# A change to a kernel

A Trainium2 kernel in raw Bass. Each change is traced through the code before it is run; then its result is given, and at the end why.

## The inputs

From the reference program:

~~~python
D_MODEL = 1024
BATCH = 1
SEQ = 256
DEPTH = 1
DEC_BATCH = 8
DEC_SEQ = 8
PAST_LEN = 2048
PAGE_SIZE = 128
HEAD_DIM = 64
MIX_WIDTH = D_MODEL
CONV_CH = MIX_WIDTH // 4
CONV_K = 31
NSA_HEADS = MIX_WIDTH // 2 // HEAD_DIM
NSA_KV_HEADS = max(1, NSA_HEADS // 4)
GQA_GROUP = NSA_HEADS // NSA_KV_HEADS
CMP_BLOCK = 64
SEL_BLOCK = 64
N_SEL = 16
WINDOW = 512
Q_BLOCK = 64
FORCE_SCORE = 1e4
RET_HEADS = MIX_WIDTH // 4 // HEAD_DIM
RET_CHUNK = 128
N_EXPERTS = 32
TOP_K = 4
D_FF = D_MODEL
SWIGLU_LIMIT = 7.0
SWIGLU_ALPHA = 1.702
MOE_BLOCK = 128
PLE_DIM = 256
DEEPNORM_ALPHA = (2 * DEPTH) ** 0.25
DEEPNORM_BETA = (8 * DEPTH) ** -0.25
LN_EPS = 1e-5
NEG_INF = -1e30
TINY = 1e-30
COL_CONV = 2 * CONV_CH
COL_Q = NSA_HEADS * HEAD_DIM
COL_KV = 6 * NSA_KV_HEADS * HEAD_DIM
COL_GATE = 3 * NSA_HEADS
COL_RET = 4 * RET_HEADS * HEAD_DIM
IN_COLS = COL_CONV + COL_Q + COL_KV + COL_GATE + COL_RET
kernel_name = 'hybrid_conv_nsa_retention_moe_decoder_step'
~~~

The reference program's inputs, by name, type and shape:

~~~text
x_prompt: float32 [1, 256, 1024]
x_sample: float32 [8, 8, 1024]
p_prompt: float32 [1, 1, 256, 256]
p_sample: float32 [1, 8, 8, 256]
cache_nsa_kv: float32 [1, 160, 128, 4, 2, 64]
cache_win_kv: float32 [1, 8, 512, 2, 2, 64]
state_ret: float32 [1, 8, 4, 64, 64]
state_conv: float32 [1, 8, 30, 256]
page_table: int32 [8, 16]
w_in: float32 [1, 1024, 2840]
w_out: float32 [1, 1024, 1024]
conv_w: float32 [1, 31, 256]
conv_b: float32 [1, 256]
conv_ln_g: float32 [1, 256]
conv_ln_b: float32 [1, 256]
ret_norm_g: float32 [1, 256]
ln1_g: float32 [1, 1024]
ln1_b: float32 [1, 1024]
w_router: float32 [1, 1024, 32]
b_router: float32 [1, 32]
w_up: float32 [1, 32, 1024, 2048]
b_up: float32 [1, 32, 2048]
w_down: float32 [1, 32, 1024, 1024]
b_down: float32 [1, 32, 1024]
w_ple: float32 [1, 256, 1024]
w_plg: float32 [1, 1024, 1024]
ln2_g: float32 [1, 1024]
ln2_b: float32 [1, 1024]
~~~

## The kernel

This version passes the check below. Parts that the changes do not touch are left out, as marked.

~~~python
import math
F = 4
D, NPR, NB, TS = 1024, 256, 8, 8
NSM = NB * TS
NT = NPR + NSM
KT = D // 128
HD, HEADS, KV, GQ = 64, 8, 2, 4
PAST, PAGE = 2048, 128
NPG = PAST // PAGE
WIN = 512
RH, CC, CK = 4, 256, 31
NE, TOPK, FF, PLE = 32, 4, 1024, 256
CAP = 128
ROUNDS = -(-NT // CAP)
ENTRY = 16
HALF = CAP // 2
ALPHA = 2 ** 0.25
EPS, TINY, NEG = 1e-5, 1e-30, -1e30
LIMIT, SALPHA = 7.0, 1.702
MT = [128, 128, 64]
# ... lines 21 to 26 stand in the diff
                 tabcmp=32, pick=4 * 128, headmask=24)
    late = dict(distp=384, distcmp=2 * 4, dmask=RH * 128, dmask_s=RH * 64, qdec=2 * 128, qmask=2 * NB * 64)
    out, ends = {}, []
    for group in (sizes, late):
        at = 0
        for k, n in group.items():
            out[k] = (at, n)
            at += n
        ends.append(at)
# ... lines 36 to 39 left out
def constants():
    import numpy as np
    lay, n, n_late, late = const_layout()
    early, retention = np.zeros((128, n), np.float32), np.zeros((128, n_late), np.float32)
# ... lines 44 to 61 left out
    ds = q[None, :] - q[:, None]
# ... lines 63 to 89 left out
    d0, d1 = p[:, None] - k0, 128 + p[:, None] - k1
    put("distp", np.concatenate([np.where(d0 >= 0, d0, far), np.where(d1 >= 0, d1, far)], 1))
    ce = (np.arange(4) + 1) * 64 - 1
    dc = np.arange(256)[:, None] - ce[None, :]
    dc = np.where(dc >= 0, dc, far)
# ... lines 95 to 101 stand in the diff
    for p in range(4):
        out += [("pt", p, 0)] + ([("oT", p - 1)] if p else []) + [("pt", p, q) for q in range(1, 6)]
        if p < 3:
            out += [("sw", p + 1, c) for c in range(6)] + [("sc", p + 1)]
        out += [("o", p)]
# ... lines 107 to 128 left out
def build(nc, A, O):
# ... lines 130 to 134 left out
    MUL, ADD, SUB, MAXOP = ALU.mult, ALU.add, ALU.subtract, ALU.max
    JOB = jobs()
    LAY, NCONST, NLATE, LATE = const_layout()
    TE, VE, SE, GE = nc.tensor, nc.vector, nc.scalar, nc.gpsimd
    ctx = ExitStack()
    with ctx:
        def sem(name):
            return ctx.enter_context(nc.semaphore(name))
        def many(name, n):
            return [sem(f"{name}{k}") for k in range(n)]
        SLOT = 2048
        YCOLS = 2 * D + 3 * 128
        SIZE = 52960 - 8 * SLOT - YCOLS
        early_part = ctx.enter_context(nc.sbuf_tensor("early", [128, 8 * SLOT], f32))
        y_part = ctx.enter_context(nc.sbuf_tensor("y_part", [128, YCOLS], f32))
        arena = ctx.enter_context(nc.sbuf_tensor("arena", [128, SIZE], f32))
        page_ids = ctx.enter_context(nc.sbuf_tensor("page_ids", [1, NB * NPG], i32))
# ... lines 152 to 156 left out
        conv_w = ctx.enter_context(nc.sbuf_tensor("conv_w", [128, 2, CK + 1], f32))
        psum = ctx.enter_context(nc.psum_tensor("psum", [128, 8, 512], f32))
        def split(a, dims):
            if len(dims) == 1:
                return a
            names = "abcd"[:len(dims)]
            return a.rearrange(f"p ({' '.join(names)}) -> p {' '.join(names)}",
                               **{x: d for x, d in zip(names, dims)})
        class Cut:
            def __init__(self, at, end, of=None):
                self.at, self.end, self.of = at, end, arena if of is None else of
            def take(self, *dims):
                a = self.of[:, self.at:self.at + math.prod(dims)]
                self.at += math.prod(dims)
                assert self.at <= self.end, (dims, self.at, self.end)
                return split(a, dims)
        U0 = 4 * SLOT
        C0 = U0 + NTILE * NT
# ... lines 175 to 178 left out
        slots01, slots23 = Cut(0, U0).take(2, NPG, 2, 128), ec0.take(2, NPG, 2, 128)
        cmp_slot = ec0.take(2, NPG, 2, 128)
        sel_slot = [slots01[:, 0], slots01[:, 1], slots23[:, 0], slots23[:, 1], cmp_slot[:, 0], cmp_slot[:, 1],
                    slots01[:, 0], slots01[:, 1]]
        w_out = Cut(0, U0).take(KT, D)
        w_plg = Cut(0, 4 * SLOT, early_part).take(KT, D)
        w_ple = Cut(4 * SLOT, 5 * SLOT, early_part).take(2, D)
        late_sb = early_part[:, 5 * SLOT:5 * SLOT + NLATE]
        assert NLATE <= 2 * SLOT
        retc = Cut(7 * SLOT, 8 * SLOT, early_part)
        s_in, q_wide = retc.take(2, NB, 64), retc.take(2, NB, 64)
        uT = Cut(U0, C0).take(NTILE, NT)
        early_sb = arena[:, C0:C0 + NCONST]
        def const(name, *dims):
            o, n = LAY[name]
            return split((late_sb if name in LATE else early_sb)[:, o:o + n], dims or (n,))
        ident, ones = const("ident"), const("ones")
# ... lines 196 to 201 stand in the diff
        hT = mixT
        xc = Cut(X0, SIZE)
        w_in = Cut(X0 + 3 * 1024, SIZE).take(4, KT, 128)
        win = xc.take(4, 2, 512)
        PT = xc.take(22, 128)
        assert xc.at <= X0 + 3072 + 4096
        xc.at = X0 + 3072 + 4096
        convP, convS, convY = xc.take(2, CK - 1 + NPR), xc.take(2, NB, CK - 1 + TS), xc.take(2, NT)
        vecs = xc.take(3, CC)
        cm, vcr = xc.take(NB, 2, 32), xc.take(2, 128)
        pc2 = Cut(X0, X0 + 3072 + 4096)
# ... lines 213 to 215 left out
        v_wide = Cut(X0, X0 + 2048).take(RH, NB, 64)
        sm = xc
        cmp_p = sm.take(2, 4)
        pcm, pgc, score, score2, score3 = sm.take(32), sm.take(32), sm.take(40), sm.take(40), sm.take(40)
        selb, st = sm.take(32), sm.take(32)
        gsig, gs, gtmp = sm.take(3, 24), sm.take(4, 3), split(PT[:, 0, 0:96], (4, 24))
# ... lines 222 to 225 left out
        stats, mv, rstd = er.take(4, 6), er.take(4, 2), er.take(4)
        su = Cut(U0 + 11 * NT, C0)
        S, Qbd, Vnew, o_rows = su.take(2688), su.take(NB, 64), su.take(2, 128), su.take(128)
        fac_pair = er.take(4, 2)
        ru = Cut(U0 + 11 * NT, C0)
# ... lines 231 to 238 stand in the diff
        ec = Cut(X0, SIZE)
        wr, br, hu, pT, xg = ec.take(KT, NE), ec.take(2, NE), ec.take(2 * FF), ec.take(2, NT), ec.take(D)
        gg, uu = ec.take(8, CAP), ec.take(8, CAP)
        bup = ec.take(NE, 16)
        NI = ROUNDS * NE
# ... lines 244 to 253 left out
        hidden = split(hu, (2, FF))
# ... lines 255 to 282 left out
        const_in, late_in, x_in, ids_in = sem("const_in"), sem("late_in"), sem("x_in"), sem("ids_in")
        w_in_here, cmp_here, sel_here = many("w_in_here", 4), many("cmp_here", 2), many("sel_here", NB)
        odd_here = many("odd_here", 2)
        batch_means = sem("batch_means")
        conv_in, vec_in, wout_in, plg_in, ple_in = sem("conv_in"), sem("vec_in"), sem("wout_in"), sem("plg_in"), sem("ple_in")
        sin_in, xrow_in, ln1_in, ln2_in, moe_in = sem("sin_in"), sem("xrow_in"), sem("ln1_in"), sem("ln2_in"), sem("moe_in")
        vnew_in = sem("vnew_in")
        conv_e, conv_ready = sem("conv_e"), sem("conv_ready")
        gsig_ready, qbd_ready = sem("gsig_ready"), sem("qbd_ready")
        means_ready, cmp_max, cmp_exp, pcm_ready = sem("means_ready"), sem("cmp_max"), sem("cmp_exp"), sem("pcm_ready")
        pgc_ready = sem("pgc_ready")
        s_max, s_exp = sem("s_max"), sem("s_exp")
        pmean_ready, pc_max, pc_exp, pc_ready = sem("pmean_ready"), sem("pc_max"), sem("pc_exp"), sem("pc_ready")
        p_max, p_exp, p_fac, p_scaled = sem("p_max"), sem("p_exp"), sem("p_fac"), sem("p_scaled")
        kd_ready, qd_ready, rets_ready = sem("kd_ready"), sem("qd_ready"), sem("rets_ready")
        ret_e, ret_done, convn_in, conv_sig, mix_ready = sem("ret_e"), sem("ret_done"), sem("convn_in"), sem("conv_sig"), sem("mix_ready")
        states_ready = sem("states_ready")
        h_ready, top_ready, top_exp, sig_e = sem("h_ready"), sem("top_ready"), sem("top_exp"), sem("sig_e")
        mask_ready, G_ready, items_ready, rank_ready = sem("mask_ready"), sem("G_ready"), sem("items_ready"), sem("rank_ready")
        w_here, up_used, down_used = many("w_here", 12), sem("up_used"), sem("down_used")
        h_stored, slots_clear, entries_in, flat_ready = sem("h_stored"), sem("slots_clear"), sem("entries_in"), sem("flat_ready")
        slots_full, xg_clear, xg_here = sem("slots_full"), sem("xg_clear"), sem("xg_here")
        x_turned, x_ready = sem("x_turned"), sem("x_ready")
        hu_ready, hu_turned, turned_read, g_ready, e_ready, act_ready = sem("hu_ready"), sem("hu_turned"), sem("turned_read"), sem("g_ready"), sem("e_ready"), sem("act_ready")
        gates_ready = sem("gates_ready")
        listed_ready = sem("listed_ready")
        slots_here, low_ready, out_full, out_read = sem("slots_here"), sem("low_ready"), sem("out_full"), sem("out_read")
        wo_shifted = sem("wo_shifted")
        sum_ready, square_ready, var2_ready, std2_ready, y_mean = sem("sum_ready"), sem("square_ready"), sem("var2_ready"), sem("std2_ready"), sem("y_mean")
# ... lines 312 to 318 stand in the diff
            return psum[:, bank(job), :]
        def full(eng, job):
            eng.wait_ge(bank_full[bank(job)], JOB[job] // 8 + 1)
        def freed(eng, job):
            eng.wait_ge(bank_free[bank(job)], JOB[job] // 8 + 1)
# ... lines 324 to 326 left out
        def steps(eng, s, start=0):
            n = [0]
            def seen(ins):
                n[0] += 1
                ins.then_inc(s, 1)
# ... lines 332 to 338 stand in the diff
            regs = [eng.alloc_register(f"page{n}") for n in range(4)]
            def page_loads(b, dst, part, here):
                with eng.Fori(0, NPG // 4) as k:
                    eng.load(regs, page_ids[0:1, bass.ds(k * 4 + b * NPG, 4)])
                    pages = [eng.snap(reg, min_val=0, max_val=A["pages"].shape[0] - 1) for reg in regs]
                    for n, page in enumerate(pages):
                        eng.dma_start(dst[:, bass.ds(k * 1024 + n * 256, 256)],
# ... lines 346 to 382 stand in the diff
            sel_load(page_loads, 6)
            full(sp, ("o", 1))
# ... lines 385 to 390 stand in the diff
            sp.dma_start(w_ple, A["w_ple"]).then_inc(ple_in, 16)
            full(sp, ("o", 3))
            sp.dma_start(w_out, A["w_out"]).then_inc(wout_in, 16)
            full(sp, ("po", 1, 3))
            sp.dma_start(pT, A["pT"]).then_inc(ple_in, 16)
            freed(sp, ("rS_s", 1))
            sp.dma_start(acc[:, 0:2], A["x_rows"][0:256].rearrange("(m p) d -> p m d", p=128)).then_inc(xrow_in, 16)
            sp.dma_start(acc[0:64, 2], A["x_rows"][256:320]).then_inc(xrow_in, 16)
            up = A["w_up"].rearrange("e (k p) n -> e k p n", p=128)
            down = A["w_down"].rearrange("e (k a p) n -> e k p a n", p=128, a=2)
            def load_up(e, k):
                src = up[e, k] if isinstance(e, int) else up[bass.ds(e, 1), k].rearrange("e p n -> (e p) n")
                sp.dma_start(chunk_in[k], src).then_inc(w_here[k], 16)
            def load_down(e, c):
                dst = chunk_in[8 + c].rearrange("p (a n) -> p a n", a=2)
                src = down[e, c] if isinstance(e, int) else down[bass.ds(e, 1), c].rearrange("e p a n -> (e p) a n")
                sp.dma_start(dst, src).then_inc(w_here[8 + c], 16)
            sp.wait_ge(rows_out, 16 * 13)
            sp.wait_ge(conv_out, 48)
            full(sp, ("mx", 2))
            sp.dma_start(ln, A["ln"][:, 0:2]).then_inc(ln1_in, 16)
            sp.dma_start(wr, A["w_router"]).then_inc(moe_in, 16)
            sp.dma_start(br, A["b_router"]).then_inc(moe_in, 16)
            sp.dma_start(bup, A["b_up"]).then_inc(moe_in, 16)
            for n in range(3):
                sp.dma_start(bdn[n * NE:(n + 1) * NE, :], A["b_down"]).then_inc(moe_in, 16)
            sp.dma_start(entries, A["entries"]).then_inc(entries_in, 16)
# ... lines 418 to 431 left out
            sp.dma_start(ln2, A["ln"][:, 2:4]).then_inc(ln2_in, 16)
# ... lines 433 to 460 left out
        def _(pe):
            def mm(out, lhsT, rhs, start, stop):
                return TE.matmul(out, lhsT, rhs, start=start, stop=stop, skip_group_check=True)
            def turn(out, in_):
                return TE.transpose(out, in_, ident[0:in_.shape[0], 0:in_.shape[0]])
            def close(ins, job):
                ins.then_inc(bank_full[bank(job)], 1)
# ... lines 468 to 479 stand in the diff
                freed(pe, ("proj", j))
            for m in range(3):
                for what, tiles in (("rowsA", (TCK, TCV, TSK, TSV)), ("rowsB", (TWK, TWV, TGATE)),
                                    ("rowsC", (TRV, TRV + 1, TRG, TRG + 1)), ("rowsD", (TRK, TRK + 1))):
                    job = (what, m)
                    open_bank(pe, job)
                    for n, t in enumerate(tiles):
                        K = 24 if t == TGATE else 128
                        last = turn(ps(job)[0:MT[m], n * 128:n * 128 + K], uT[0:K, t, tok(m)])
# ... lines 489 to 491 left out
            for p in range(4):
                last = mm(ps(("gates",))[:, 24 * p:24 * p + 24], const("pick", 4, 128)[0:64, p], gsig[0:64, 2], True, True)
# ... lines 494 to 496 left out
            def sample_cmp(p):
                job = ("sc", p)
                open_bank(pe, job)
                pe.wait_ge(batch_means, 2 * p + 2)
# ... lines 501 to 514 left out
            def sample_scores(p):
                for c in range(6):
                    job = ("sw", p, c)
                    open_bank(pe, job)
                    for b2 in range(2):
                        b = 2 * p + b2
                        pe.wait_ge(sel_here[b], 16 if b in (5, 7) else 16 * (NPG + 1))
                        if b in (5, 7):
                            pe.wait_ge(odd_here[b // 2 - 2], 16 * NPG)
# ... lines 524 to 536 left out
            def part_of_output(p, values, begin, end):
                for n in range(begin, end):
                    v, rows, t = values[n]
# ... lines 540 to 663 left out
            for c in range(3):
# ... lines 665 to 682 left out
                for hp in range(2):
                    for z in range(2):
                        hh = 2 * hp + z
                        last = mm(ps(("ro", c, z))[0:M, hh * 64:hh * 64 + 64], attT[0:M, hh, 0:M], rvR[0:M, c, hh * 64:hh * 64 + 64], True, c != 1)
                        if hp and c != 1:
                            close(last, ("ro", c, z))
                    if c == 1:
                        for z in range(2):
                            hh = 2 * hp + z
                            last = mm(ps(("ro", c, z))[0:M, hh * 64:hh * 64 + 64], q_dec[head(hh), hh // 2], S1[head(hh), hh // 2], False, True)
                            if hp:
                                close(last, ("ro", c, z))
                if c < 2:
                    job = ("rS", c)
                    open_bank(pe, job)
                    pe.wait_ge(kd_ready, c + 1)
                    for hh in range(RH):
                        last = mm(ps(job)[head(hh), (hh // 2) * 64:(hh // 2) * 64 + 64], kd[:, hh * 64:hh * 64 + 64],
# ... lines 701 to 707 stand in the diff
                    last = turn(ps(job)[0:MT[c], k * 128:k * 128 + 128], convY[:, k, tok(c)])
                close(last, job)
            for z in range(2):
                open_bank(pe, ("ri", z))
            for hp in range(2):
                for b in range(NB):
                    for z in range(2):
                        job, hh = ("ri", z), 2 * hp + z
                        last = mm(ps(job)[0:64, hh * 64:hh * 64 + 64], q_wide[head(hh), hh // 2, b],
                                  s_in[head(hh), hh // 2, b], b == 0, b == NB - 1)
                        if hp and b == NB - 1:
                            close(last, job)
            for hp in range(2):
                job = ("rS_s", hp)
                open_bank(pe, job)
                for hh in (2 * hp, 2 * hp + 1):
                    last = mm(ps(job)[head(hh), :], kd[0:64, hh * 64:hh * 64 + 64], v_wide[0:64, hh], True, True)
# ... lines 725 to 733 left out
            for m in range(3):
# ... lines 735 to 737 left out
                for k in range(4):
                    src = (convR if k < 2 else retR)[0:MT[m], m, (k % 2) * 128:(k % 2) * 128 + 128]
# ... lines 740 to 823 left out
            for m in range(3):
                for c in range(2):
                    job, at = ("bd", m, c), NE * ((2 * m + c) % 3)
# ... lines 827 to 887 left out
            def item(i, begin, end):
                here = is_many(i)
# ... lines 890 to 929 left out
            def last_rows(r):
# ... lines 931 to 933 left out
                here = is_many(i)
# ... lines 935 to 965 left out
            n_items = pe.value_load(items_i[0:1, 0:1], min_val=NE, max_val=NI)
# ... lines 967 to 972 left out
        def _(act):
            seen = steps(act, act_step)
            def root(n, v):
                act.wait_ge(var_ready, n + 1)
                SE.activation(v, v, ACT.Sqrt).then_inc(std_ready, 1)
            def take(job, *pairs):
                full(act, job)
# ... lines 980 to 1003 stand in the diff
                take(("rowsB", m), (kvR[0:M, m, 4:6], b[0:M, 0:256].rearrange("p (a b) -> p a b", a=2)),
                     (gateR[0:M, m], b[0:M, 256:280]))
                freed(act, ("rowsB", m))
                SE.activation(gsig[0:M, m], gateR[0:M, m], ACT.Sigmoid).then_inc(gsig_ready, 1)
                take(("rowsD", m), (rkR[0:M, m], ps(("rowsD", m))[0:M, 0:256]))
            freed(act, ("rowsA", 2))
            full(act, ("rowsD", 2))
            act.wait_ge(conv_ready, 1)
            act.dma_start(Vnew[0:64, 0], kvR[0:64, 2, 5]).then_inc(vnew_in, 16)
            act.dma_start(Vnew[64:128, 1], kvR[0:64, 2, 3]).then_inc(vnew_in, 16)
            def exp_s(p, n):
                a, b = ((0, 576), (576, 2688))[n]
# ... lines 1016 to 1041 stand in the diff
            SE.activation(pcs, pcs, ACT.Exp).then_inc(pc_exp, 1)
            def soften(m):
                Kq = 128 * (m // 8 + 1)
                for b2 in range(2):
                    act.wait_ge(p_max, 2 * m + b2 + 1)
                    SE.activation(Sp[:, m % 4, b2, 0:Kq], Sp[:, m % 4, b2, 0:Kq], ACT.Exp, bias=nmxp[:, m % 4, b2:b2 + 1],
                                  accum_out=sump[:, m % 4, b2:b2 + 1]).then_inc(p_exp, 1)
            def scale_p(m):
                act.wait_ge(p_fac, m + 1)
                Kq = 128 * (m // 8 + 1)
                for b2 in range(2):
                    last = SE.activation(Sp[:, m % 4, b2, 0:Kq], Sp[:, m % 4, b2, 0:Kq], ACT.Copy, scale=facp[:, m % 4, b2:b2 + 1])
# ... lines 1054 to 1068 left out
            SE.activation(sig[:, 0:2], rgR[:, 0:2], ACT.Sigmoid).then_inc(ret_e, 1)
            SE.activation(sig[0:64, 2], rgR[0:64, 2], ACT.Sigmoid).then_inc(ret_e, 1)
# ... lines 1071 to 1074 left out
            for m in range(3):
# ... lines 1076 to 1078 left out
                SE.activation(sig[0:M, m], convR[0:M, m], ACT.Sigmoid).then_inc(conv_sig, 1)
            act.wait_ge(rows_out, 16 * 13)
# ... lines 1081 to 1094 left out
            SE.activation(sg[0:64, 0:512], ps(("wo", 2, 0))[64:128], ACT.Copy).then_inc(wo_shifted, 1)
# ... lines 1096 to 1100 left out
            for m in range(3):
                M = MT[m]
                act.wait_ge(top_ready, m + 1)
                SE.activation(g4[0:M, m], top8[0:M, m, 0:4], ACT.Exp, bias=neg_top[0:M, m:m + 1], accum_out=gsum[0:M, m:m + 1]).then_inc(top_exp, 1)
            def squash_gate(m):
                M = MT[m]
                for c in range(2):
# ... lines 1108 to 1111 left out
                    SE.activation(sg[0:M, 0:512], ps(job)[0:M], ACT.Sigmoid).then_inc(bank_free[bank(job)], 1)
            def rows_copy(i):
                act.wait_ge(x_turned, i + 1)
                SE.activation(x_sb.rearrange("p (a k) n -> p a (k n)", a=2), psum[:, 6:8, :], ACT.Copy).then_inc(x_ready, 1)
            def last_squash():
# ... lines 1117 to 1120 left out
                SE.activation(sg[0:64, 512:D], ps(job)[64:128], ACT.Sigmoid).then_inc(bank_free[bank(job)], 1)
            squash_gate(0)
            squash_gate(1)
            act.wait_ge(rows_out, 16 * 13)
# ... lines 1125 to 1128 left out
            def hidden_copy(i, many_slots):
                with act.If(many_slots > 0):
                    act.wait_ge(up_used, i * 8 + 8)
                    SE.activation(hidden.rearrange("p g (b n) -> p (g b) n", b=2), psum[:, 0:4, :], ACT.Copy).then_inc(hu_ready, 1)
                with act.If(many_slots < 1):
                    act.wait_ge(up_used, i * 8 + 8)
                    SE.activation(hidden[:, 0].rearrange("p (b n) -> p b n", b=2), psum[:, 0:2, :], ACT.Copy).then_inc(hu_ready, 1)
# ... lines 1136 to 1145 left out
            def squash(i, many_slots):
                with act.If(many_slots > 0):
                    act.wait_ge(g_ready, i + 1)
                    SE.activation(act_sb, gg, ACT.Sigmoid, scale=SALPHA).then_inc(e_ready, 1)
                with act.If(many_slots < 1):
                    act.wait_ge(g_ready, i + 1)
                    SE.activation(act_sb[:, :, 0:HALF], gg[:, :, 0:HALF], ACT.Sigmoid, scale=SALPHA).then_inc(e_ready, 1)
            def item(i, end):
                here = is_many(i)
# ... lines 1155 to 1174 left out
            def statistics():
                for m in range(3):
# ... lines 1177 to 1179 left out
                    SE.activation(spare, acc[0:M, m], ACT.Copy, scale=-1.0 / D, accum_out=mean).then_inc(y_mean, 1)
                    act.wait_ge(y_mean, m + 1)
                    SE.activation(spare, acc[0:M, m], ACT.Square, bias=mean, accum_out=y_sq[0:M, m:m + 1]).then_inc(square_ready, 1)
                    act.wait_ge(var2_ready, m + 1)
                    SE.activation(y_std[0:M, m:m + 1], y_sq[0:M, m:m + 1], ACT.Sqrt).then_inc(std2_ready, 1)
# ... lines 1185 to 1195 left out
        def _(dve):
            seen = steps(dve, dve_step)
            def take(job, *pairs):
                full(dve, job)
                for dst, src in pairs:
                    last = VE.tensor_copy(dst, src)
                last.then_inc(bank_free[bank(job)], 1)
                freed(dve, job)
# ... lines 1204 to 1209 left out
            def normed(seen, src, dst, n, width, mvt, stt, rs):
                for k in range(n):
                    w = width // n
                    seen(VE.bn_stats(stt[:, k], src[:, k * w:(k + 1) * w]))
                seen(VE.bn_aggr(mvt, stt[:, 0:n]))
                inverse_root(seen, rs, mvt[:, 1:2])
                seen(VE.tensor_scalar(dst, src, mvt[:, 0:1], rs, SUB, MUL))
            for k in range(2):
                VE.memset(convP[:, k, 0:CK - 1], 0.0)
            seen(VE.memset(score, -1.0))
            def cache_means(b):
                dve.wait_ge(cmp_here[b % 2], 16 * NPG * (b // 2 + 1))
                for kind in range(2):
                    last = VE.tensor_reduce(cm[:, b, kind].rearrange("p (a b) -> p a b", b=2),
# ... lines 1224 to 1242 stand in the diff
                take(("rowsA", m), (kvR[0:M, m, 0:4], a[0:M].rearrange("p (a b) -> p a b", a=4)))
                take(("rowsC", m), (rvR[0:M, m], c[0:M, 0:256]), (rgR[0:M, m], c[0:M, 256:512]))
            for kind, t in enumerate((TCK, TCV)):
                seen(VE.tensor_reduce(cmp_p[:, kind], uT[:, t, 0:NPR].rearrange("p (n s) -> p n s", s=64), AX, ADD))
            VE.tensor_scalar(cmp_p, cmp_p, 1.0 / 64, None, MUL).then_inc(pmean_ready, 1)
# ... lines 1248 to 1251 left out
            for g in range(2):
                gp = slice(g * 64, g * 64 + 64)
                last = VE.tensor_copy(Qbd[gp, :, g * 32:g * 32 + 32].rearrange("p b (i t) -> p b i t", t=TS),
                                      uT[gp, TQ:TQ + 4, NPR:NT].rearrange("p i (b t) -> p b i t", t=TS))
# ... lines 1256 to 1265 left out
            def add_bias(p):
                if p:
                    full(dve, ("pt", p - 1, 5))
                for c in range(6):
# ... lines 1270 to 1275 left out
                    else:
                        at = 640 + 512 * (c - 2)
# ... lines 1278 to 1299 left out
            def select(p):
                job = ("imp", p)
                full(dve, job)
                VE.tensor_copy(score[:, 1:31], ps(job)[:, 1:31]).then_inc(bank_free[bank(job)], 1)
# ... lines 1304 to 1326 left out
            def take_output(p):
                src = ps(("oT", p))[:, 0:128].rearrange("p (b g i t) -> p b g i t", b=2, g=2, i=4)
                cols = slice(NPR + 16 * p, NPR + 16 * p + 16)
                full(dve, ("oT", p))
                for g in range(2):
                    gp = slice(g * 64, g * 64 + 64)
                    last = VE.tensor_copy(mixT[gp, 2:6, cols].rearrange("p i (b t) -> p i b t", b=2),
                                          src[gp, :, g].rearrange("p b i t -> p i b t"))
                last.then_inc(bank_free[bank(("oT", p))], 1)
            add_bias(0)
            compressed(0)
            select(0)
            cache_means(6)
            for p in range(4):
                if p == 0:
                    cache_means(7)
                if p:
                    take_output(p - 1)
                for q in (1, 3):
                    take(("pt", p, q), (PT[:, 4 * q:4 * q + 4], ps(("pt", p, q)).rearrange("p (a b) -> p a b", a=4)))
                b = ps(("pt", p, 5))
                take(("pt", p, 5), (PT[:, 20], b[:, 0:128]), (PT[0:32, 21], b[0:32, 128:256]))
                factor(p, 1)
# ... lines 1350 to 1433 left out
            def conv_norm(m):
# ... lines 1435 to 1438 left out
                VE.tensor_tensor(convR[0:M, m], convR[0:M, m], vecs[0:M, 1], ADD).then_inc(convn_in, 1)
            dve.wait_ge(vec_in, 16)
            for c in range(2):
# ... lines 1442 to 1445 left out
                if c:
                    full(dve, ("ro", 0, 1))
                    VE.tensor_tensor(q_dec, uT[:, TRQ:TRQ + 2, 128:256], const("qdec", 2, 128), MUL).then_inc(qd_ready, 1)
# ... lines 1449 to 1564 left out
            def place(m):
# ... lines 1566 to 1570 left out
                at = rank[0:M, m]
# ... lines 1572 to 1669 left out
            dve.wait_ge(rows_out, 16 * 13)
# ... lines 1671 to 1683 left out
            def hidden_rows(i, e, many_slots):
# ... lines 1685 to 1692 left out
                def rows(n):
# ... lines 1694 to 1696 left out
                    VE.tensor_scalar(u, u, LIMIT, -LIMIT, ALU.min, MAXOP).then_inc(dve_loop, 4)
                    dve.wait_ge(g_ready, i + 1)
                    dve.wait_ge(dve_loop, i * LINKS + 4)
                    VE.scalar_tensor_tensor(out=u, in0=u, scalar=1.0, in1=g, op0=ADD, op1=MUL).then_inc(dve_loop, 6)
                    dve.wait_ge(dve_loop, i * LINKS + LINKS)
# ... lines 1702 to 1788 left out
            n_items = dve.value_load(items_i[0:1, 0:1], min_val=NE, max_val=NI)
# ... lines 1790 to 1792 left out
            with dve.If(n_items > NE):
# ... lines 1794 to 1796 left out
                    add_round(1)
                    stream(2)
                    finish(2)
                with dve.If(n_items < 2 * NE + 1):
# ... lines 1801 to 1841 stand in the diff
            freed(pool, ("rS_s", 1))
            pool.dma_start(O["ret_s"], s_in).then_inc(states_out, 16)
            pool.wait_ge(entries_in, 16)
            pool.wait_ge(slots_clear, 16)
            pool.wait_ge(xg_clear, 1)
            for m in range(3):
                pool.wait_ge(flat_ready, m + 1)
                for k in range(TOPK):
                    pool.indirect_dma_start(out=slot_dram, out_offset=bass.IndirectOffsetOnAxis(ap=flat_i[0:MT[m], m, k:k + 1], axis=0),
# ... lines 1851 to 1855 left out
            def gather(i):
                pool.indirect_dma_start(out=xg, out_offset=None, in_=h_dram,
                                        in_offset=bass.IndirectOffsetOnAxis(ap=listed[:, i:i + 1] if i else slots[:, 0, 0:1].bitcast(u32), axis=0),
                                        bounds_check=NT - 1, oob_is_err=False).then_inc(xg_here, 16)
# ... lines 1860 to 1875 left out
            for m in range(3):
                pool.wait_ge(y_out, m + 1)
                pool.dma_start(O["y"][m * 128:m * 128 + MT[m]], acc[0:MT[m], m]).then_inc(y_stored, 16)
            pool.wait_ge(conv_out, 48)
            pool.wait_ge(wincopy_out, 16)
            pool.wait_ge(rows_out, 16 * 13)
# ... lines 1882 to 1884 left out
def lay_out(x):
# ... lines 1886 to 1888 left out
    rows = np.concatenate([a["x_prompt"].reshape(NPR, D), a["x_sample"].reshape(NSM, D)])
    pr = np.concatenate([a["p_prompt"].reshape(NPR, PLE), a["p_sample"].reshape(NSM, PLE)])
    w = a["w_in"][0]
    at = {}
    o = 0
    for name, n in (("a", 256), ("g", 256), ("q", 512), ("kv", 768), ("gate", 24), ("rq", 256), ("rk", 256), ("rv", 256), ("rg", 256)):
        at[name] = w[:, o:o + n]
# ... lines 1896 to 1902 left out
    w_in = cols.reshape(KT, 128, NTILE, 128).transpose(2, 1, 0, 3)
    cache = a["cache_nsa_kv"][0].reshape(-1, PAGE, 4, 128)
    pages = np.stack([cache[:, :, 0].transpose(0, 2, 1), cache[:, :, 1].transpose(0, 2, 1),
# ... lines 1906 to 1916 left out
    early, late = constants()
# ... lines 1918 to 1921 left out
    out = dict(
        xT=ktiles(c(rows.T)), pT=ktiles(c(pr.T)), x_rows=rows, w_in=w_in, pages=pages.reshape(len(cache), 128, 512),
# ... lines 1924 to 1928 left out
        state_conv=a["state_conv"][0].transpose(2, 0, 1).reshape(2, 128, NB, CK - 1).transpose(1, 0, 2, 3),
        conv_w=cw.T.reshape(2, 128, CK + 1).transpose(1, 0, 2),
        state_ret=a["state_ret"][0].reshape(NB, 2, 2, 64, 64).transpose(2, 3, 1, 0, 4).reshape(128, 2, NB, 64),
        vecs=spread(np.stack([a["conv_ln_g"][0], a["conv_ln_b"][0], a["ret_norm_g"][0]])),
        ln=spread(np.stack([a["ln1_g"][0], a["ln1_b"][0], a["ln2_g"][0], a["ln2_b"][0]])),
        early=early, late=late,
        empty=np.full((CAP * ROUNDS * NE, ENTRY), 1 << 24, np.int32), entries=entries)
    return {k: c(v) for k, v in out.items()}
OUTPUTS = dict(y=(NT, D), nsa_p=(NPR, 4, 128), nsa_s=(NSM, 4, 128), win_p=(NPR, 2, 128), win_s=(NB, WIN, 256),
               ret_p=(128, 2, 64), ret_s=(128, 2, NB, 64), conv_p=(128, 2, CK - 1), conv_s=(128, 2, NB, CK - 1))
def kernel(**inputs):
# ... lines 1940 to 1945 left out
    A = {k: nc.dram_tensor(f"in_{k}", v.shape, mybir.dt.from_np(v.dtype), kind="ExternalInput").ap() for k, v in arrays.items()}
    O = {k: nc.dram_tensor(f"out_{k}", s, mybir.dt.float32, kind="ExternalOutput").ap() for k, s in OUTPUTS.items()}
    build(nc, A, O)
    run = run_bass_kernel_spmd(nc, [{f"in_{k}": v for k, v in arrays.items()}], core_ids=[0])
# ... lines 1950 to 1958 left out
~~~

## The check

Each version is built for the chip and then run in the instruction-level simulator with its race detector on. The run must end, and the outputs must be finite and agree with the reference within bounds. A version can fail by a data race, a semaphore race, a deadlock, NaN or inf, wrong values, a read of memory that it has not written, or a refusal by the build. The simulator fills memory that was never written with NaN and refuses most reads of bytes that still belong to an earlier tile.

## Change 1, to the kernel above

~~~diff
--- before.py
+++ after.py
@@ -21,6 +21,7 @@
 SPACED = [4 + 5 * k for k in range(6)]
 TQ, TCK, TSK, TWK, TRQ, TRK, TA, TG, TCV, TSV, TWV, TGATE, TRV, TRG = 0, 4, 5, 6, 7, 9, 11, 13, 15, 16, 17, 18, 19, 21
 NTILE = 23
+ORDER = [TG, TG + 1, TA, TA + 1] + [t for t in range(NTILE) if not TA <= t < TG + 2]
 def const_layout():
     sizes = dict(ident=128, lower=128, ones=128, headsum=128, iota=128, kdec=RH, kdec_s=RH,
                  cdec=2, cdec_s=2, bmask=NB, tabwin=WIN, tabsel=WIN, chunkbase=4, tabnew=4 * 128,
@@ -95,7 +96,7 @@
     put("distcmp", np.stack([dc[:128], dc[128:]], 1))
     return early, retention
 def jobs():
-    out = [("proj", j) for j in range(NTILE)]
+    out = [("proj", j) for j in ORDER]
     out += [(w, m) for m in range(3) for w in ("rowsA", "rowsB", "rowsC", "rowsD")]
     out += [("gates",)]
     out += [("sw", 0, c) for c in range(6)] + [("sc", 0), ("imp", 0), ("vc", 0)]
@@ -196,6 +197,7 @@
         rc = Cut(R0, M0)
         er = Cut(0, YCOLS, y_part)
         kvR, gateR = er.take(3, 6, 128), er.take(3, 24)
+        conv_state = split(y_part[:, 0:2 * NB * (CK - 1)], (2, NB, CK - 1))
         rvR, rgR, rkR = rc.take(3, 256), rc.take(3, 256), rc.take(3, 256)
         xT = Cut(M0, X0).take(KT, NT)
         mixT = Cut(M0, X0).take(KT, NT)
@@ -231,8 +233,7 @@
         attT, q_dec, kd = ru.take(RH, 128), ru.take(2, 128), ru.take(256)
         S1, S2 = ru.take(2, 64), ru.take(2, 64)
         retR, convR, sig = ru.take(3, 256), ru.take(3, 256), ru.take(3, 256)
-        conv_t = Cut(C0 - NPR, C0).take(NPR)
-        assert ru.at <= C0 - NPR and su.at <= C0 - NPR
+        assert ru.at <= C0 and su.at <= C0
         acc = Cut(U0, C0).take(3, D)
         h = Cut(U0 + 3 * D, C0).take(3, D)
         ln = Cut(R0, M0).take(2, D)
@@ -312,7 +313,7 @@
         y_stored, var_ready, std_ready = sem("y_stored"), sem("var_ready"), sem("std_ready")
         y_ready, y_out = sem("y_ready"), sem("y_out")
         rows_out, states_out, wincopy_out, conv_out = sem("rows_out"), sem("states_out"), sem("wincopy_out"), sem("conv_out")
-        dve_step, act_step, pool_step, dve_loop, dve_tail = sem("dve_step"), sem("act_step"), sem("pool_step"), sem("dve_loop"), sem("dve_tail")
+        dve_step, act_step, conv_step, dve_loop, dve_tail = sem("dve_step"), sem("act_step"), sem("conv_step"), sem("dve_loop"), sem("dve_tail")
         def bank(job):
             return JOB[job] % 8
         def ps(job):
@@ -332,7 +333,7 @@
                 eng.wait_ge(s, start + n[0])
             seen.count = n
             return seen
-        CONV_STEPS = 2 * 2 * (1 + 2 * (CK - 1))
+        CONV_STEPS = 2 * 2 * CK
         NSLOPE = [-(2.0 ** -(hh + 1)) for hh in range(HEADS)]
         block = ctx.enter_context(nc.Block())
         def page_loader(eng):
@@ -346,37 +347,35 @@
                                       A["pages"][bass.ds(page, 1), :, part * 256:part * 256 + 256].rearrange("a p n -> (a p) n"))\
                             .then_inc(here, 16)
             return page_loads
-        def four_pages(eng):
-            regs = [eng.alloc_register(f"four{n}") for n in range(4)]
-            def load(b, k, here):
-                at, dst = b * NPG + k * 4, sel_slot[b].rearrange("p a b c -> p (a b c)")
-                eng.load(regs, page_ids[0:1, at:at + 4])
-                for n, reg in enumerate(regs):
-                    page = eng.snap(reg, min_val=0, max_val=A["pages"].shape[0] - 1)
-                    eng.dma_start(dst[:, k * 1024 + n * 256:k * 1024 + n * 256 + 256],
-                                  A["pages"][bass.ds(page, 1), :, 256:512].rearrange("a p n -> (a p) n")).then_inc(here, 16)
-            return load
         def sel_load(page_loads, b):
             page_loads(b, sel_slot[b].rearrange("p a b c -> p (a b c)"), 1, sel_here[b])
+        def cmp_load(eng, page_loads, b):
+            if b >= 2:
+                eng.wait_ge(batch_means, b - 1)
+            page_loads(b, cmp_slot[:, b % 2].rearrange("p a b c -> p (a b c)"), 0, cmp_here[b % 2])
         def window_load(eng, b):
             eng.dma_start(win[:, b % 4], A["windows"][b]).then_inc(sel_here[b], 16)
         @block.sync
         def _(sp):
             sp.dma_start(page_ids[:, :], A["page_table"]).then_inc(ids_in, 16)
             page_loads = page_loader(sp)
-            def cmp_load(b):
-                if b >= 2:
-                    sp.wait_ge(batch_means, b - 1)
-                page_loads(b, cmp_slot[:, b % 2].rearrange("p a b c -> p (a b c)"), 0, cmp_here[b % 2])
             sp.wait_ge(ids_in, 16)
             sp.wait_ge(x_in, 16)
-            sp.wait_ge(w_in_here[0], 16)
+            sp.dma_start(conv_state, A["state_conv"]).then_inc(conv_in, 16)
+            sp.dma_start(conv_w[:, :, :], A["conv_w"]).then_inc(conv_in, 16)
+            cmp_load(sp, page_loads, 0)
+            for b in range(3):
+                window_load(sp, b)
+            cmp_load(sp, page_loads, 2)
             sp.dma_start(early_sb, A["early"]).then_inc(const_in, 16)
+            cmp_load(sp, page_loads, 4)
+            cmp_load(sp, page_loads, 6)
+            sp.dma_start(vecs, A["vecs"]).then_inc(vec_in, 16)
+            full(sp, ("proj", ORDER[-1]))
+            window_load(sp, 3)
+            sp.wait_ge(batch_means, NB - 1)
+            sel_load(page_loads, 4)
             sp.dma_start(slot_dram, A["empty"]).then_inc(slots_clear, 16)
-            for b in range(NB):
-                cmp_load(b)
-            sp.wait_ge(batch_means, NB)
-            sel_load(page_loads, 4)
             full(sp, ("o", 0))
             window_load(sp, 4)
             window_load(sp, 5)
@@ -385,6 +384,16 @@
             window_load(sp, 6)
             window_load(sp, 7)
             sp.dma_start(w_plg, A["w_plg"]).then_inc(plg_in, 16)
+            for m in range(3):
+                for w in ("rowsA", "rowsB"):
+                    freed(sp, (w, m))
+            for m in range(2):
+                sp.dma_start(O["nsa_p"][m * 128:m * 128 + 128], kvR[:, m, 0:4]).then_inc(rows_out, 16)
+                sp.dma_start(O["win_p"][m * 128:m * 128 + 128], kvR[:, m, 4:6]).then_inc(rows_out, 16)
+            sp.dma_start(O["nsa_s"], kvR[0:64, 2, 0:4]).then_inc(rows_out, 16)
+            for b in range(NB):
+                rows = kvR[b * TS:(b + 1) * TS, 2, 4:6].rearrange("p a b -> p (a b)")
+                sp.dma_start(O["win_s"][b, WIN - TS:WIN], rows).then_inc(rows_out, 16)
             full(sp, ("o", 2))
             sp.dma_start(late_sb, A["late"]).then_inc(late_in, 16)
             sp.dma_start(s_in, A["state_ret"]).then_inc(sin_in, 16)
@@ -468,12 +477,12 @@
             def tok(m):
                 return slice(m * 128, m * 128 + MT[m])
             pe.wait_ge(x_in, 16)
-            for j in range(NTILE):
+            for n, j in enumerate(ORDER):
                 job = ("proj", j)
                 open_bank(pe, job)
-                pe.wait_ge(w_in_here[j % 4], 16 * (j // 4 + 1))
+                pe.wait_ge(w_in_here[n % 4], 16 * (n // 4 + 1))
                 for k in range(KT):
-                    last = mm(ps(job)[:, 0:NT], w_in[:, j % 4, k], xT[:, k], k == 0, k == KT - 1)
+                    last = mm(ps(job)[:, 0:NT], w_in[:, n % 4, k], xT[:, k], k == 0, k == KT - 1)
                 close(last, job)
             pe.wait_ge(const_in, 16)
             for j in range(NTILE):
@@ -701,7 +710,7 @@
                                   rvR[:, c, hh * 64:hh * 64 + 64], True, True)
                     close(last, job)
                 if c == 0:
-                    pe.wait_ge(pool_step, CONV_STEPS)
+                    pe.wait_ge(conv_step, CONV_STEPS)
                 job = ("cv", c)
                 open_bank(pe, job)
                 for k in range(2):
@@ -980,24 +989,35 @@
                 for dst, src in pairs:
                     last = SE.activation(dst, src, ACT.Copy)
                 last.then_inc(bank_free[bank(job)], 1)
-            def tile_load(j):
-                act.dma_start(w_in[:, j % 4], A["w_in"][j]).then_inc(w_in_here[j % 4], 16)
+            def tile_load(n):
+                act.dma_start(w_in[:, n % 4], A["w_in"][ORDER[n]]).then_inc(w_in_here[n % 4], 16)
+            page_regs = [act.alloc_register(f"sel_page{n}") for n in range(4)]
+            def page_group(n):
+                b, k = n // 4, n % 4
+                act.load(page_regs, page_ids[0:1, b * NPG + k * 4:b * NPG + k * 4 + 4])
+                for q in range(4):
+                    page = act.snap(page_regs[q], min_val=0, max_val=A["pages"].shape[0] - 1)
+                    act.dma_start(sel_slot[b][:, k * 4 + q].rearrange("p a b -> p (a b)"),
+                                  A["pages"][bass.ds(page, 1), :, 256:512].rearrange("a p n -> (a p) n")).then_inc(sel_here[b], 16)
             act.dma_start(xT, A["xT"]).then_inc(x_in, 16)
-            for j in range(4):
-                tile_load(j)
-            act.dma_start(convS[:, 0, :, 0:CK - 1], A["state_conv"][:, 0]).then_inc(conv_in, 16)
-            act.dma_start(convS[:, 1, :, 0:CK - 1], A["state_conv"][:, 1]).then_inc(conv_in, 16)
-            act.dma_start(conv_w[:, :, :], A["conv_w"]).then_inc(conv_in, 16)
-            act.dma_start(vecs, A["vecs"]).then_inc(vec_in, 16)
-            for j in range(NTILE):
+            for n in range(4):
+                tile_load(n)
+            for n, j in enumerate(ORDER):
                 full(act, ("proj", j))
                 scale = 0.125 if j in (TQ, TQ + 1, TQ + 2, TQ + 3, TRK, TRK + 1) else 1.0
                 SE.activation(uT[:, j], ps(("proj", j))[:, 0:NT], ACT.Copy, scale=scale).then_inc(bank_free[bank(("proj", j))], 1)
-                if j + 4 < NTILE:
-                    tile_load(j + 4)
-            freed(act, ("proj", TG))
-            freed(act, ("proj", TG + 1))
-            SE.activation(uT[:, TG:TG + 2], uT[:, TG:TG + 2], ACT.Sigmoid).then_inc(conv_e, 1)
+                if n + 4 < NTILE:
+                    tile_load(n + 4)
+                if n == 3:
+                    act.wait_ge(conv_in, 32)
+                    SE.activation(convS[:, 0, :, 0:CK - 1], conv_state[:, 0], ACT.Copy)
+                    SE.activation(convS[:, 1, :, 0:CK - 1], conv_state[:, 1], ACT.Copy)
+                    freed(act, ("proj", TG))
+                    freed(act, ("proj", TG + 1))
+                    SE.activation(uT[:, TG:TG + 2], uT[:, TG:TG + 2], ACT.Sigmoid).then_inc(conv_e, 1)
+                    act.wait_ge(ids_in, 16)
+                if 7 <= n:
+                    page_group(n - 7)
             for m in range(3):
                 M = MT[m]
                 b = ps(("rowsB", m))
@@ -1016,26 +1036,16 @@
                 act.wait_ge(s_max, 2 * p + n + 1)
                 SE.activation(S[:, a:b], S[:, a:b], ACT.Exp, bias=nmx[:, n + 1:n + 2],
                               accum_out=sums[:, n + 1:n + 2]).then_inc(s_exp, 1)
-            pages_of = four_pages(act)
             for p in range(4):
                 exp_s(p, 0)
                 act.wait_ge(cmp_max, p + 1)
                 SE.activation(st, st, ACT.Exp, bias=nmx[:, 0:1], accum_out=sums[:, 0:1]).then_inc(cmp_exp, 1)
-                if p in (1, 2):
-                    pages_of(2 * p + 3, 2, odd_here[p - 1])
                 exp_s(p, 1)
-                if p in (1, 2):
-                    pages_of(2 * p + 3, 3, odd_here[p - 1])
                 if p:
                     full(act, ("o", p - 1))
                 take(("vc", p), (vcr[0:32], ps(("vc", p))[0:32, 0:256].rearrange("p (a b) -> p a b", a=2)))
                 for q in (0, 2, 4):
                     take(("pt", p, q), (PT[:, 4 * q:4 * q + 4], ps(("pt", p, q)).rearrange("p (a b) -> p a b", a=4)))
-                if p == 0:
-                    act.wait_ge(batch_means, NB)
-                if p < 2:
-                    for k in range(2):
-                        pages_of(2 * p + 5, k, odd_here[p])
             full(act, ("o", 3))
             take(("pcv",), (vcp[0:4], ps(("pcv",))[0:4, 0:128]))
             act.wait_ge(pc_max, 1)
@@ -1224,19 +1234,34 @@
                                             cmp_slot[:, b % 2, :, kind].rearrange("p a (b s) -> p a b s", b=2), AX, ADD)
                 seen(last)
                 VE.tensor_scalar(cm[:, b], cm[:, b], 1.0 / 64, None, MUL).then_inc(batch_means, 1)
-            for b in range(6):
-                cache_means(b)
-            seen(VE.memset(score[:, 0:1], 1e4))
-            seen(VE.memset(score[:, 31:33], 1e4))
             dve.wait_ge(conv_e, 1)
             freed(dve, ("proj", TA))
             freed(dve, ("proj", TA + 1))
-            dve.wait_ge(conv_in, 48)
+            dve.wait_ge(conv_in, 32)
             VE.tensor_tensor(convP[:, :, CK - 1:], uT[:, TA:TA + 2, 0:NPR], uT[:, TG:TG + 2, 0:NPR], MUL)
             for k in range(2):
                 last = VE.tensor_tensor(convS[:, k, :, CK - 1:], uT[:, TA + k, NPR:NT].rearrange("p (b t) -> p b t", t=TS),
                                         uT[:, TG + k, NPR:NT].rearrange("p (b t) -> p b t", t=TS), MUL)
             last.then_inc(conv_ready, 1)
+            def conv_taps(taps):
+                for t in taps:
+                    for k in range(2):
+                        for n, (dst, src) in enumerate(((convY[:, k, 0:NPR], convP[:, k, t:t + NPR]),
+                                                        (convY[:, k, NPR:NT].rearrange("p (b t) -> p b t", t=TS), convS[:, k, :, t:t + TS]))):
+                            step = 4 * t + 2 * k + n
+                            if t:
+                                dve.wait_ge(conv_step, step - 3)
+                                ins = VE.scalar_tensor_tensor(out=dst, in0=src, scalar=conv_w[:, k, t:t + 1], in1=dst, op0=MUL, op1=ADD)
+                            else:
+                                ins = VE.tensor_scalar(dst, src, conv_w[:, k, 0:1], conv_w[:, k, CK:CK + 1], MUL, ADD)
+                            ins.then_inc(conv_step, 1)
+            dve.wait_ge(conv_ready, 1)
+            for b in range(6):
+                conv_taps(range(5 * b, 5 * b + 5))
+                cache_means(b)
+            conv_taps(range(30, CK))
+            seen(VE.memset(score[:, 0:1], 1e4))
+            seen(VE.memset(score[:, 31:33], 1e4))
             for m in range(3):
                 M = MT[m]
                 a, c = ps(("rowsA", m)), ps(("rowsC", m))
@@ -1801,41 +1826,20 @@
                     finish(1)
         @block.gpsimd
         def _(pool):
-            seen = steps(pool, pool_step)
             pool.wait_ge(ids_in, 16)
             pool.wait_ge(x_in, 16)
             page_loads = page_loader(pool)
-            for b in range(4):
-                sel_load(page_loads, b)
-                if b == 3:
-                    full(pool, ("proj", NTILE - 1))
-                window_load(pool, b)
-            pool.wait_ge(conv_in, 48)
+            for b in (1, 3, 5, 7):
+                cmp_load(pool, page_loads, b)
+            pool.wait_ge(batch_means, NB)
+            page_loads(5, sel_slot[5].rearrange("p a b c -> p (a b c)"), 1, odd_here[0])
+            full(pool, ("o", 0))
+            page_loads(7, sel_slot[7].rearrange("p a b c -> p (a b c)"), 1, odd_here[1])
             pool.wait_ge(conv_ready, 1)
-            full(pool, ("rowsC", 2))
-            for k in range(2):
-                parts = [(convY[:, k, 0:NPR], conv_t, lambda t, k=k: convP[:, k, t:t + NPR]),
-                         (convY[:, k, NPR:NT].rearrange("p (b t) -> p b t", t=TS),
-                          conv_t[:, 0:NSM].rearrange("p (b t) -> p b t", t=TS), lambda t, k=k: convS[:, k, :, t:t + TS])]
-                for dst, tmp, src in parts:
-                    seen(GE.tensor_scalar(dst, src(0), conv_w[:, k, 0:1], conv_w[:, k, CK:CK + 1], MUL, ADD))
-                    for t in range(1, CK):
-                        seen(GE.tensor_scalar(tmp, src(t), conv_w[:, k, t:t + 1], None, MUL))
-                        seen(GE.tensor_tensor(dst, dst, tmp, ADD))
             pool.dma_start(O["conv_p"], convP[:, :, NPR:NPR + CK - 1]).then_inc(conv_out, 16)
             for k in range(2):
                 pool.dma_start(O["conv_s"][:, k], convS[:, k, :, TS:TS + CK - 1]).then_inc(conv_out, 16)
             pool.dma_start(O["win_s"][:, 0:WIN - TS], A["cache_win"][:, TS:WIN]).then_inc(wincopy_out, 16)
-            for m in range(3):
-                for w in ("rowsA", "rowsB"):
-                    freed(pool, (w, m))
-            for m in range(2):
-                pool.dma_start(O["nsa_p"][m * 128:m * 128 + 128], kvR[:, m, 0:4]).then_inc(rows_out, 16)
-                pool.dma_start(O["win_p"][m * 128:m * 128 + 128], kvR[:, m, 4:6]).then_inc(rows_out, 16)
-            pool.dma_start(O["nsa_s"], kvR[0:64, 2, 0:4]).then_inc(rows_out, 16)
-            for b in range(NB):
-                rows = kvR[b * TS:(b + 1) * TS, 2, 4:6].rearrange("p a b -> p (a b)")
-                pool.dma_start(O["win_s"][b, WIN - TS:WIN], rows).then_inc(rows_out, 16)
             freed(pool, ("rS", 1))
             pool.dma_start(O["ret_p"], S2).then_inc(states_out, 16)
             freed(pool, ("rS_s", 0))
~~~

### Trace

1. Hunks in diff order.
- `ORDER` puts TG, TG+1, TA, TA+1 first, then the other 19 tiles. `jobs()` numbers the projections in that order.
- `conv_state` is a view of `y_part` columns 0..479. `conv_t` goes.
- `pool_step` becomes `conv_step`, and `CONV_STEPS` becomes 124.
- `four_pages` goes, and `cmp_load` takes an engine.
- SP gets `conv_state`, `conv_w`, the even cmp loads, windows, `vecs` and the `rows_out` stores.
- PE indexes `w_in` by `n`.
- ACT gets ORDER loads, copies into `convS`, an early sigmoid and `page_group`.
- DVE gets the conv taps, mixed with `cache_means`.
- Pool gets the odd cmp loads and the pages of batches 5 and 7, and loses the convolution.

2. ORDER is [13,14,11,12] plus 0..10 and 15..22: 4+11+8 = 23 tiles, each once. Later jobs keep their numbers. TG is job 0 (bank 0), TA is job 2 (bank 2), and tile 22 is job 22 (bank 6, value 3). PE's trip n=0 waits 16 on `w_in_here[0]`, n=9 waits 48 on semaphore 1, and n=22 waits 96 on semaphore 2. `tile_load(n)` raises that same `n % 4`. The refill n+4 is issued after `full(act, ("proj", j))`, so its slot has been read. The output `uT[:, j]` still uses the tile's true index, and the scale depends on j.

3. Does `conv_state` meet `kvR`? `kvR` starts at column 0 of the same `y_part`, and `kvR[:, 0, 0:4]` is columns 0..511. The first writer there is DVE's `take(("rowsA", m), ...)`, after `dve.wait_ge(conv_e, 1)`. ACT raises `conv_e` on the sigmoid that follows both copies. The Trainium skill states that the ScalarE queue is strict FIFO, so the copies precede that completion. ACT's own `rowsB` writes start at column 512. The shape (128,2,8,30) matches `lay_out`, and `YCOLS` = 2432 leaves room.

4. `conv_in` now gets two increments of 16, and both printed waits are for 32. ACT fills `convS` columns 0..29 and DVE columns 30..37. `conv_w` is covered by DVE's wait. The later wait on `conv_ready` orders DVE's own products before the taps. The zero columns of `convP` are written before `seen(VE.memset(score, -1.0))`, which waits.

5. The taps: step = 4t+2k+n. At t=0 steps 0..3 initialise four disjoint pieces of `convY`. At t=1, k=0, n=0, step 4 waits for 1, the completion of step 0, its own predecessor. At t=15, k=1, n=0, step 62 waits for 59, the completion of step 58. At t=30 the last step, 123, waits for 120, after step 119. The ranges 0..4 up to 25..29 and then 30 give 31 taps and 124 increments, equal to 2*2*31. PE waits for 124 before its transposes. This supplies a semaphore between dependent steps; by the skill, the DRAIN alone does not make a same-engine read-after-write safe.

6. Operand legality: `scalar_tensor_tensor` has two fp32 SBUF tensors starting at partition 0 and a [128,1] fp32 scalar. The t=0 instruction has two fp32 pointer scalars of one dtype. Exact in-place access has no shifted overlap. The tap arithmetic is the same multiply followed by an add.

7. `convY` is now written during the projections; are w_in loads beneath it? `w_in` starts at X0+3072 and has 4*8*128 = 4096 columns, ending at X0+7168. `xc.at` is set to X0+7168 before `convP`, so they are disjoint. The removed `full(pool, ("rowsC", 2))` guarded the scratch in the tail of `uT`; that scratch is gone.

8. Windows 0..2 occupy X0..X0+3071. Window 3 is exactly `w_in[:, 0]`, and SP waits `full(sp, ("proj", ORDER[-1]))` before loading it. Matmuls complete in order, so slot 0 has been read.

9. Cmp loads: b=0 and b=1 need no slot release. b=2 waits `batch_means` 1, b=3 waits 2, b=6 waits 5 and b=7 waits 6. Each means that slot's previous batch was reduced. `cmp_here[0]` comes only from SP and `cmp_here[1]` only from Pool; each next group of 256 starts after the prior one was consumed.

10. Does a cycle arise? DVE's early part needs `conv_e`, which needs four projections and SP's first two DMAs. `const_in` waits behind cmp 2, which needs only `cache_means(0)`; the projections do not need constants. Batch 6 needs value 5 and batch 7 value 6, both reached in the six-trip loop. SP's wait for 7 needs `select(0)`, thus batches 0 and 1, whose windows precede that wait. Window 3 also precedes it. No cycle is found here.

11. `page_group` runs for n=7..22, as groups 0..15: batch 0 k=0, then batch 2 k=0 at group 8, and last batch 3 k=3. Each batch gets 16 pages (256) plus a window (16), matching `16 * (NPG + 1)`. `ids_in` is awaited at n=3. `sel_slot[b][:, k*4+q]` is 256 columns, the same offset as k*1024+q*256.

12. Reused slots: batch 4 takes cmp slot 0 after `batch_means` 7, so batch 6 was read. Batch 5 takes cmp slot 1 after 8. Batch 7 takes `slots01[:, 1]` after `full(pool, ("o", 0))`, which follows PE's use of batch 1. `odd_here` gets 16*16 each, as PE waits. Window 4 also follows `o` 0.

13. Removed waits: ACT's `batch_means` wait went with its page loads. Pool's `full(..., NTILE - 1)` moved to SP. The `rowsA`/`rowsB` `freed` waits moved with the stores, and 4+1+8 = 13 stores remain. Their source stays in `kvR` until `rows_out`, awaited at 16*13. `conv_out` keeps three stores after `conv_ready`.

14. The early sigmoid needs `freed` of TG and TG+1 (bank 0 and 1, value 1), raised by ACT itself. DVE waits for TA and TA+1 in banks 2 and 3. `uT` readers elsewhere follow PE's loop over all 23 `freed` waits, through the row jobs.

15. `vec_in` gets one DMA before DVE's wait of 16. `slots_clear` is still raised on SP ahead of Pool's scatter. The 64 `snap` results on ACT replace 32; their register cost is not printed. Left-out Pool lines that might use `seen` are not visible.

16. The riskiest new access is `conv_state` over `kvR`; `dve.wait_ge(conv_e, 1)` closes it. The in-place taps are closed by `dve.wait_ge(conv_step, step - 3)`. No fault follows from the printed lines, so the forecast is a pass, with the left-out lines and `snap` as remaining doubt.

Verdict before the run: it passes the check (chance of passing: 82 in 100).

### Result

The version passed the check.

## Why change 1 passed

A near version failed with a data race:

~~~text
RaceCondition: Single-core race (core 0)
WRITE(early) without proper synchronization with prior op WRITE(early) that updates sel_here5 to 16, but this WRITE only waited on sel_here5 >= 0. Both are SDMA packets (numbered per (queue, engine) ring, over the whole run, in the order their producers registered them): prior is packets on HWDGE queue of SP (qSPDynamicHW) engines 0,1,2,3,4,5,6,7,8,9,10,11,12,13,14,15 (#89 on engine 0); current is packets on HWDGE queue of Activation (qActDynamicHW) engines 0,1,2,3,4,5,6,7,8,9,10,11,12,13,14,15 (#90 on engine 0): different DMA queues, and nothing but a waited semaphore orders packets across qu [cut]
[cut]
~~~

From that version to this one (the hunks that bear on the fault; 2 others are left out):

~~~diff
--- before.py
+++ after.py
@@ -348,14 +348,4 @@
                             .then_inc(here, 16)
             return page_loads
-        def four_pages(eng):
-            regs = [eng.alloc_register(f"four{n}") for n in range(4)]
-            def load(b, k, here):
-                at, dst = b * NPG + k * 4, sel_slot[b].rearrange("p a b c -> p (a b c)")
-                eng.load(regs, page_ids[0:1, at:at + 4])
-                for n, reg in enumerate(regs):
-                    page = eng.snap(reg, min_val=0, max_val=A["pages"].shape[0] - 1)
-                    eng.dma_start(dst[:, k * 1024 + n * 256:k * 1024 + n * 256 + 256],
-                                  A["pages"][bass.ds(page, 1), :, 256:512].rearrange("a p n -> (a p) n")).then_inc(here, 16)
-            return load
         def sel_load(page_loads, b):
             page_loads(b, sel_slot[b].rearrange("p a b c -> p (a b c)"), 1, sel_here[b])
@@ -386,6 +376,4 @@
             sp.wait_ge(batch_means, NB - 1)
             sel_load(page_loads, 4)
-            sp.wait_ge(batch_means, NB)
-            sel_load(page_loads, 5)
             sp.dma_start(slot_dram, A["empty"]).then_inc(slots_clear, 16)
             full(sp, ("o", 0))
@@ -1049,14 +1037,9 @@
                 SE.activation(S[:, a:b], S[:, a:b], ACT.Exp, bias=nmx[:, n + 1:n + 2],
                               accum_out=sums[:, n + 1:n + 2]).then_inc(s_exp, 1)
-            pages_of = four_pages(act)
             for p in range(4):
                 exp_s(p, 0)
                 act.wait_ge(cmp_max, p + 1)
                 SE.activation(st, st, ACT.Exp, bias=nmx[:, 0:1], accum_out=sums[:, 0:1]).then_inc(cmp_exp, 1)
-                if p in (1, 2):
-                    pages_of(2 * p + 3, 2, odd_here[p - 1])
                 exp_s(p, 1)
-                if p in (1, 2):
-                    pages_of(2 * p + 3, 3, odd_here[p - 1])
                 if p:
                     full(act, ("o", p - 1))
@@ -1064,9 +1047,4 @@
                 for q in (0, 2, 4):
                     take(("pt", p, q), (PT[:, 4 * q:4 * q + 4], ps(("pt", p, q)).rearrange("p (a b) -> p a b", a=4)))
-                if p == 0:
-                    act.wait_ge(batch_means, NB)
-                if p < 2:
-                    for k in range(2):
-                        pages_of(2 * p + 5, k, odd_here[p])
             full(act, ("o", 3))
             take(("pcv",), (vcp[0:4], ps(("pcv",))[0:4, 0:128]))
@@ -1850,4 +1832,8 @@
             for b in (1, 3, 5, 7):
                 cmp_load(pool, page_loads, b)
+            pool.wait_ge(batch_means, NB)
+            page_loads(5, sel_slot[5].rearrange("p a b c -> p (a b c)"), 1, odd_here[0])
+            full(pool, ("o", 0))
+            page_loads(7, sel_slot[7].rearrange("p a b c -> p (a b c)"), 1, odd_here[1])
             pool.wait_ge(conv_ready, 1)
             pool.dma_start(O["conv_p"], convP[:, :, NPR:NPR + CK - 1]).then_inc(conv_out, 16)
~~~

The easiest place to break is the loading of batches 5 and 7. `sel_slot[5]` is `cmp_slot[:, 1]`.

In the near version two queues filled it. SP ran `sel_load(page_loads, 5)`, raising `sel_here[5]`. ACT ran `pages_of(2 * p + 5, k, odd_here[p])` at p = 0 and `pages_of(2 * p + 3, ...)` at p = 1, also batch 5. Both sides waited only for `batch_means` to reach `NB`, which frees the slot from the compressed reads but does not order one writer after the other. The message shows this: a prior SP write that updates `sel_here5`, and an ACT write to `early` that waited on it only for 0. The pair is these two: SP's only other load that raises `sel_here[5]`, `window_load(sp, 5)`, writes `win` in `arena` and not `early`, and of ACT's page loads only those of batch 5 use `sel_slot[5]`.

Here both loaders are gone. Pool alone runs `page_loads(5, ..., odd_here[0])` after `pool.wait_ge(batch_means, NB)`. ACT's `page_group` covers batches 0 to 3 only. PE waits 16 on `sel_here[5]` for the window and 16 * 16 = 256 on `odd_here[0]`.

The deciding rule is a skill page's: a DMA's write is ordered after an earlier DMA's write by a completion wait, not by their queues. The message agrees.

On a chip. No chip run of this version is shown, and a pass in the simulator leaves that open.

The trace in hindsight. The forecast was right. Step 12 decided it: "Batch 5 takes cmp slot 1 after 8", with `odd_here` raised 256 by Pool. Step 11 limits ACT's groups to batches 0 to 3, and step 13 notes that ACT's old page loads went. The trace never asked outright whether two queues fill one slot, and it ranked `conv_state` over `kvR` as riskiest instead. One step slips: step 10 says that `conv_e` needs "SP's first two DMAs", but SP's first DMA is `page_ids`, which SP awaits through `ids_in`; the two that raise `conv_in` are its second and third. The conclusion that no cycle arises is untouched. Recounted: 124 tap increments, 272 per batch in 0 to 3, 13 stores, 64 snaps against 32. Step 12's release of batch 1 by `o` 0 rests partly on left-out PE lines, and step 15 on a register cost not printed. The pass settles for the simulator the doubts over `snap` and over an unseen Pool `seen`.

To carry over. When page loads move between DMA queues, list every queue that writes each slot, and check that its loads write disjoint bytes or that a completion wait orders the writers; a wait for readers that come before both writers does not order the two writers.
